# Two-layer transformer trunk with gated FFNs and three-branch token mixing

A Trainium2 kernel in Tile, and a series of changes to it. Each change is traced through the code, then its result is given.

The kernel keeps 256 tokens of width 1024 in the SBUF tile `h` and applies two layers, each an FFN, a mixing block (latent attention, differential attention and pooling) and a second FFN. Weights stream through the `wp` pool, three slots per tag, and `wsplit` splits each, the pool weights excepted, into a float32r high part and a remainder, so that `mm3` forms the products with them from three TensorE matmuls accumulated in PSUM. Each `Norm` holds transposed, gain-scaled activations in `hi` and `lo`, while its per-token factor `r` is applied after the product. Large tiles share seven slots under tag `s8` and three under tag `y`. Semaphores are generated from the reads and writes in code order: a read waits for the writes that stand before it, and a later write waits for the earlier reads and writes of the same bytes, except that two TensorE instructions get queue order only.

## The inputs

The reference program's inputs, by name, type and shape:

~~~text
x: float32 [1, 256, 1024]
positions: int32 [1, 256]
ffn1_norm: float32 [2, 1024]
ffn1_w_gate: float32 [2, 1024, 2816]
ffn1_w_up: float32 [2, 1024, 2816]
ffn1_w_down: float32 [2, 2816, 1024]
mix_norm: float32 [2, 1024]
w_in: float32 [2, 1024, 5536]
mla_q_norm: float32 [2, 256]
mla_w_uq: float32 [2, 256, 768]
mla_kv_norm: float32 [2, 128]
mla_w_ukv: float32 [2, 128, 1024]
diff_lambda_q1: float32 [2, 32]
diff_lambda_k1: float32 [2, 32]
diff_lambda_q2: float32 [2, 32]
diff_lambda_k2: float32 [2, 32]
diff_subln: float32 [2, 64]
pool_w: float32 [2, 4, 128, 128]
pool_b: float32 [2, 4, 128]
pool_scale: float32 [2, 512]
w_branch: float32 [2, 3, 512, 1024]
w_out: float32 [2, 1024, 1024]
ffn2_norm: float32 [2, 1024]
ffn2_w_gate: float32 [2, 1024, 2816]
ffn2_w_up: float32 [2, 1024, 2816]
ffn2_w_down: float32 [2, 2816, 1024]
final_norm: float32 [1024]
~~~

## The kernel

This version passes the check below.

~~~python
import math
from contextlib import ExitStack
import numpy as np
import concourse.bass as bass
import concourse.tile as tile
from concourse import mybir
from concourse.masks import make_identity
from concourse._compat import with_exitstack
F32 = mybir.dt.float32
F32R = mybir.dt.float32r
I32 = mybir.dt.int32
AF = mybir.ActivationFunctionType
ALU = mybir.AluOpType
AX = mybir.AxisListType
P = 128
D = 1024
S = 256
DEPTH = 2
DFF = 2816
EPS = 1e-6
KD = D // P
KF = DFF // P
NH = 8
ROPE_HALF = 16
MLA_SCALE = 96.0 ** -0.5
DIFF_SCALE = 32.0 ** -0.5
NEG = -1e30
C_CQ, C_DQ, C_DK, C_DV, C_P, C_G = 0, 416, 928, 1440, 1952, 2464
SM_F1, SM_MX, SM_F2, SM_QN, SM_KVN, SM_SUB, SM_PB, SM_PS, SM_N = 0, 8, 16, 24, 26, 27, 28, 32, 36
SM_INV = SM_N * DEPTH
SM_RC = SM_INV + ROPE_HALF
SM_DS = SM_RC + 64
SM_SL = SM_DS + 4
SM_W = SM_SL + NH
def ffn_chunks():
    c = 0
    while c < DFF:
        n = min(512, DFF - c)
        yield c, n
        c += n
def plan():
    tiles = []
    def add(name, layer, k, nk, c, nc_):
        tiles.append((name, layer, k, nk, c, nc_))
    def ffn(layer, pre):
        for c, n in ffn_chunks():
            step = 4 if n == 512 else 8
            for w in ("gate", "up"):
                for k in range(0, KD, step):
                    add(f"{pre}_w_{w}", layer, k, step, c, n)
        for half in range(2):
            for k in range(0, KF, 4):
                add(f"{pre}_w_down", layer, k, min(4, KF - k), half * 512, 512)
    for l in range(DEPTH):
        ffn(l, "ffn1")
        for c, n in ((C_CQ, 416), (C_P, 512), (C_DQ, 512)):
            for k in (0, 4):
                add("w_in", l, k, 4, c, n)
        add("mla_w_uq", l, 0, 2, 0, 768)
        add("ukv", l, 0, 1, 0, 1024)
        for c in (C_DK, C_DV):
            for k in (0, 4):
                add("w_in", l, k, 4, c, 512)
        add("pool", l, 0, 4, 0, 128)
        for half in range(2):
            for i in range(3):
                for k in (0, 4):
                    add("w_in", l, k, 4, C_G + i * D + half * 512, 512)
        for half in range(2):
            for i in (2, 0, 1):
                add(f"w_branch{i}", l, 0, 4, half * 512, 512)
        for half in range(2):
            for k in (0, 4):
                add("w_out", l, k, 4, half * 512, 512)
        ffn(l, "ffn2")
    return tiles
@with_exitstack
def trunk(ctx, tc, x, positions, wall, small, lamrow, fnorm, out):
    nc = tc.nc
    offs, off = {}, 0
    for t in plan():
        offs[t] = off
        off += P * t[3] * t[5]
    const = ctx.enter_context(tc.tile_pool(name="const", bufs=1))
    wp = ctx.enter_context(tc.tile_pool(name="wp", bufs=3))
    s8 = ctx.enter_context(tc.tile_pool(name="s8", bufs=1))
    tp = ctx.enter_context(tc.tile_pool(name="tp", bufs=2))
    sp = ctx.enter_context(tc.tile_pool(name="sp", bufs=4))
    pa = ctx.enter_context(tc.tile_pool(name="pa", bufs=4, space=bass.MemoryType.PSUM))
    pt = ctx.enter_context(tc.tile_pool(name="pt", bufs=3, space=bass.MemoryType.PSUM))
    po = ctx.enter_context(tc.tile_pool(name="po", bufs=1, space=bass.MemoryType.PSUM))
    def acc():
        return pa.tile([P, 512], F32, tag="acc", name="acc")
    def trp():
        return pt.tile([P, 512], F32, tag="tr", name="tr")
    def big(shape, dt, name):
        return s8.tile(shape, dt, tag="s8", name=name, bufs=7)
    def big2(shape, dt, name):
        return s8.tile(shape, dt, tag="y", name=name, bufs=3)
    h = const.tile([P, 2, D], F32, name="h")
    ident = const.tile([P, P], F32, name="ident")
    sm = const.tile([P, SM_W], F32, name="sm")
    mhalf = const.tile([P, 16], F32, name="mhalf")
    def load_x(n):
        for t in range(2):
            nc.sync.dma_start(out=h[:, t, n * 512:(n + 1) * 512], in_=x[t * P:(t + 1) * P, n * 512:(n + 1) * 512])
    load_x(0)
    nc.scalar.dma_start(out=sm, in_=small)
    make_identity(nc, ident)
    nc.vector.memset(mhalf, -0.5)
    def col(l, at, n=1):
        return sm[:, l * SM_N + at:l * SM_N + at + n]
    def wsrc(spec):
        _, _, _, nk, _, n = spec
        return wall[offs[spec]:offs[spec] + P * nk * n].rearrange("(p k n) -> p k n", p=P, k=nk)
    def wraw(spec):
        raw = wp.tile([P, spec[3], spec[5]], F32, tag="raw", name="raw")
        nc.sync.dma_start(out=raw, in_=wsrc(spec))
        return raw
    def wsplit(spec):
        _, _, _, nk, _, n = spec
        raw = wp.tile([P, nk, n], F32, tag="raw", name="raw")
        hi = wp.tile([P, nk, n], F32R, tag="hi", name="hi")
        lo = wp.tile([P, nk, n], F32R, tag="lo", name="lo")
        first = offs[spec] < 2 * P * 2048
        step = 1 if first else nk
        for k in range(0, nk, step):
            ks = slice(k, k + step)
            nc.sync.dma_start(out=raw[:, ks], in_=wsrc(spec)[:, ks])
            if offs[spec] == 0 and k == 1:
                load_x(1)
        fl = lambda a: a.rearrange("p k n -> p (k n)")
        rawf, hif, lof = fl(raw), fl(hi), fl(lo)
        step = n if first else nk * n // 2
        for k in range(0, nk * n, step):
            ks = slice(k, k + step)
            nc.scalar.copy(out=hif[:, ks], in_=rawf[:, ks])
            nc.vector.tensor_tensor(out=lof[:, ks], in0=rawf[:, ks], in1=hif[:, ks].bitcast(F32), op=ALU.subtract)
        return hi, lo
    def mm3(ps, lh, ll, rh, rl, start, stop):
        nc.tensor.matmul(ps, lhsT=lh, rhs=rh, start=start, stop=False)
        nc.tensor.matmul(ps, lhsT=lh, rhs=rl, start=False, stop=False)
        nc.tensor.matmul(ps, lhsT=ll, rhs=rh, start=False, stop=stop)
    def gemm_tokens(specs, xh, xl, n, before=None):
        ps = [acc(), acc()]
        last = specs[-1][2] + specs[-1][3] - 1
        for i, spec in enumerate(specs):
            wh, wl = wsplit(spec)
            if before and i == len(specs) - 1:
                before()
            order = [(j, t) for j in range(spec[3]) for t in range(2)]
            if i == len(specs) - 1:
                order.sort(key=lambda jt: jt[1])
            for j, t in order:
                k = spec[2] + j
                if True:
                    tk = slice(t * P, (t + 1) * P)
                    mm3(ps[t][:, :n], xh(k)[:, tk], xl(k)[:, tk], wh[:, j, :], wl[:, j, :], k == 0, k == last)
        return ps
    def rsqrt_mean(dst, src, n):
        nc.vector.tensor_scalar(out=dst, in0=src, scalar1=1.0 / n, scalar2=EPS, op0=ALU.mult, op1=ALU.add)
        nc.gpsimd.tensor_tensor(out=dst, in0=dst, in1=mhalf[:, :dst.shape[1]], op=ALU.pow)
    class Norm:
        def __init__(self, l, at):
            self.l, self.at, self.second = l, at, False
            self.hi = big([P, KD, S], F32R, "uhi")
            self.lo = big([P, KD, S], F32R, "ulo")
            self.ss = sp.tile([P, 2, 2], F32, tag="ss", name="ss", bufs=2)
        def half(self, n, squares=True):
            for j in range(2):
                ps = trp()
                for i in range(2):
                    k = n * 4 + j * 2 + i
                    for t in range(2):
                        nc.tensor.transpose(
                            out=ps[:, (i * 2 + t) * P:(i * 2 + t + 1) * P],
                            in_=h[:, t, k * P:(k + 1) * P], identity=ident)
                for i in range(2):
                    k = n * 4 + j * 2 + i
                    g = col(self.l, self.at + k)
                    src = ps[:, i * S:(i + 1) * S]
                    nc.scalar.activation(out=self.hi[:, k, :], in_=src, func=AF.Identity, scale=g)
                    nc.vector.scalar_tensor_tensor(
                        out=self.lo[:, k, :], in0=src, scalar=g, in1=self.hi[:, k, :].bitcast(F32),
                        op0=ALU.mult, op1=ALU.subtract)
            if squares:
                self.squares(n)
        def squares(self, n):
            if self.second:
                for t in range(2):
                    sq = tp.tile([P, 512], F32, tag="C", name="sq")
                    hs = h[:, t, n * 512:(n + 1) * 512]
                    nc.gpsimd.tensor_tensor(out=sq, in0=hs, in1=hs, op=ALU.mult)
                    nc.vector.tensor_reduce(out=self.ss[:, n, t:t + 1], in_=sq, axis=AX.X, op=ALU.add)
                return
            for t in range(2):
                sq = tp.tile([P, 512], F32, tag="C", name="sq")
                nc.scalar.activation(out=sq, in_=h[:, t, n * 512:(n + 1) * 512], func=AF.Square,
                                     accum_out=self.ss[:, n, t:t + 1])
        def factor(self):
            self.r = sp.tile([P, 2], F32, tag="r", name="r", bufs=2)
            nc.vector.tensor_tensor(out=self.r, in0=self.ss[:, 0, :], in1=self.ss[:, 1, :], op=ALU.add)
            rsqrt_mean(self.r, self.r, D)
        def xh(self, k):
            return self.hi[:, k, :]
        def xl(self, k):
            return self.lo[:, k, :]
    def split_evac(hi, lo, src, scale=None):
        if scale is None:
            nc.scalar.copy(out=hi, in_=src)
            nc.vector.tensor_tensor(out=lo, in0=src, in1=hi.bitcast(F32), op=ALU.subtract)
        else:
            nc.scalar.activation(out=hi, in_=src, func=AF.Identity, scale=scale)
            nc.vector.scalar_tensor_tensor(out=lo, in0=src, scalar=scale, in1=hi.bitcast(F32),
                                           op0=ALU.mult, op1=ALU.subtract)
    def ffn(l, pre, u, following, midway=None):
        ghi = [big([P, 8, S], F32R, "ghi") for _ in range(3)]
        glo = [big2([P, 8, S], F32R, "glo") for _ in range(3)]
        for c, n in ffn_chunks():
            if c == 1024 and midway:
                midway(u.r)
            step = 4 if n == 512 else 8
            ks = range(0, KD, step)
            pg = gemm_tokens([(f"{pre}_w_gate", l, k, step, c, n) for k in ks], u.xh, u.xl, n,
                             (lambda: u.half(1, False)) if u.second else None)
            if c == 0:
                if u.second:
                    u.squares(0)
                    u.squares(1)
                    u.second = False
                u.factor()
            sg = [tp.tile([P, 512], F32, tag="B", name="sg") for _ in range(2)]
            for t in range(2):
                nc.scalar.activation(out=sg[t][:, :n], in_=pg[t][:, :n], func=AF.Silu, scale=u.r[:, t:t + 1])
            pu = gemm_tokens([(f"{pre}_w_up", l, k, step, c, n) for k in ks], u.xh, u.xl, n)
            g = [tp.tile([P, 512], F32, tag="A", name="g", bufs=4) for _ in range(2)]
            for t in range(2):
                nc.vector.scalar_tensor_tensor(out=g[t][:, :n], in0=pu[t][:, :n], scalar=u.r[:, t:t + 1],
                                               in1=sg[t][:, :n], op0=ALU.mult, op1=ALU.mult)
            for j in range(0, n // P, 2):
                ps = trp()
                for i in range(2):
                    for t in range(2):
                        nc.tensor.transpose(out=ps[:, (i * 2 + t) * P:(i * 2 + t + 1) * P],
                                            in_=g[t][:, (j + i) * P:(j + i + 1) * P], identity=ident)
                k = c // P + j
                split_evac(ghi[k // 8][:, k % 8:k % 8 + 2, :].rearrange("p k s -> p (k s)"),
                           glo[k // 8][:, k % 8:k % 8 + 2, :].rearrange("p k s -> p (k s)"), ps)
        nxt = following() if following else None
        for half in range(2):
            pd = gemm_tokens([(f"{pre}_w_down", l, k, min(4, KF - k), half * 512, 512) for k in range(0, KF, 4)],
                             lambda k: ghi[k // 8][:, k % 8, :], lambda k: glo[k // 8][:, k % 8, :], 512)
            for t in range(2):
                hs = h[:, t, half * 512:(half + 1) * 512]
                nc.vector.scalar_tensor_tensor(out=hs, in0=pd[t], scalar=0.5, in1=hs, op0=ALU.mult, op1=ALU.add)
            if nxt:
                nxt.half(half)
            elif l == DEPTH - 1 and pre == "ffn2":
                last_half(half)
        return nxt
    cosk = const.tile([P, 2, ROPE_HALF], F32, name="cosk")
    sink = const.tile([P, 2, ROPE_HALF], F32, name="sink")
    cosq = const.tile([P, 2, ROPE_HALF], F32, name="cosq")
    sinq = const.tile([P, 2, ROPE_HALF], F32, name="sinq")
    mask = const.tile([P, S], F32, name="mask")
    ndist = const.tile([P, 2, S], F32, name="ndist")
    neglam = const.tile([P, DEPTH], F32, name="neglam")
    subc = const.tile([P, DEPTH], F32, name="subc")
    groups = [(0, range(p, NH, 2), P) for p in range(2)]
    groups += [(1, range(p + 4 * j, p + 4 * j + 4, 2), S) for j in range(2) for p in range(2)]
    def tables(after):
        pi = sp.tile([P, 2], I32, tag="pi", name="pi", bufs=1)
        pr = tp.tile([P, S], I32, tag="C", name="pr")
        nc.gpsimd.tensor_copy(out=pi, in_=after)
        nc.gpsimd.tensor_copy(out=pr[:, :2], in_=after)
        nc.scalar.dma_start(out=pi, in_=positions.rearrange("b (t p) -> (b p) t", p=P))
        nc.scalar.dma_start(out=pr, in_=positions.broadcast_to([P, S]))
        part = big([P, 2, 2, S], F32, "part")
        ci = sp.tile([P, 2, 2], I32, tag="ci", name="ci", bufs=1)
        cf = sp.tile([P, 2, 2], F32, tag="cf", name="cf", bufs=1)
        ri = tp.tile([P, 2, S], I32, tag="C", name="ri")
        rf = tp.tile([P, 2, S], F32, tag="B", name="rf")
        for src, di, df in ((pi, ci, cf), (pr, ri, rf)):
            nc.vector.tensor_scalar(out=di[:, 0, :], in0=src, scalar1=12, scalar2=None, op0=ALU.arith_shift_right)
            nc.vector.tensor_scalar(out=di[:, 1, :], in0=src, scalar1=4095, scalar2=None, op0=ALU.bitwise_and)
            nc.vector.tensor_copy(out=df, in_=di)
        for t in range(2):
            nc.vector.tensor_scalar(out=part[:, t, 0, :], in0=rf[:, 0, :], scalar1=cf[:, 0, t:t + 1], scalar2=4096.0,
                                    op0=ALU.subtract, op1=ALU.mult)
            nc.vector.tensor_scalar(out=part[:, t, 1, :], in0=rf[:, 1, :], scalar1=cf[:, 1, t:t + 1], scalar2=None,
                                    op0=ALU.subtract)
            nc.vector.tensor_tensor(out=part[:, t, 0, :], in0=part[:, t, 0, :], in1=part[:, t, 1, :], op=ALU.add)
            nc.vector.scalar_tensor_tensor(out=ndist[:, t, :], in0=part[:, t, 0, :], scalar=-1.0, in1=part[:, t, 0, :],
                                           op0=ALU.mult, op1=ALU.min)
            nc.gpsimd.affine_select(out=ndist[:, t, :], in_=ndist[:, t, :], compare_op=ALU.is_ge, fill=-1e33,
                                    base=t * P, pattern=[[-1, S]], channel_multiplier=1)
        nc.gpsimd.memset(mask, 0.0)
        nc.gpsimd.affine_select(out=mask, in_=mask, compare_op=ALU.is_ge, fill=NEG,
                                base=P, pattern=[[-1, S]], channel_multiplier=1)
        pf = sp.tile([P, 2], F32, tag="pf", name="pf", bufs=1)
        nc.vector.tensor_copy(out=pf, in_=pi)
        ang = sp.tile([P, 2, ROPE_HALF], F32, tag="ang", name="ang", bufs=1)
        kk = sp.tile([P, 2, ROPE_HALF], F32, tag="kk", name="kk", bufs=1)
        for t in range(2):
            nc.vector.tensor_scalar(out=ang[:, t, :], in0=sm[:, SM_INV:SM_INV + ROPE_HALF], scalar1=pf[:, t:t + 1],
                                    scalar2=None, op0=ALU.mult)
        nc.vector.tensor_scalar(out=kk, in0=ang, scalar1=1.0 / (2.0 * math.pi), scalar2=12582912.0,
                                op0=ALU.mult, op1=ALU.add)
        nc.vector.tensor_scalar(out=kk, in0=kk, scalar1=-12582912.0, scalar2=None, op0=ALU.add)
        rest = 2.0 * math.pi
        for bits in (5, 13, 21, 40):
            c = math.floor(rest * 2.0 ** bits) / 2.0 ** bits if bits < 40 else rest
            rest -= c
            nc.vector.scalar_tensor_tensor(out=ang, in0=kk, scalar=-c, in1=ang, op0=ALU.mult, op1=ALU.add)
        lim = 3.1415925
        nc.vector.tensor_scalar(out=ang, in0=ang, scalar1=lim, scalar2=-lim, op0=ALU.min, op1=ALU.max)
        nc.scalar.activation(out=sink, in_=ang, func=AF.Sin)
        nc.scalar.activation(out=kk, in_=ang, func=AF.Abs)
        nc.vector.tensor_scalar(out=kk, in0=kk, scalar1=-1.0, scalar2=math.pi / 2, op0=ALU.mult, op1=ALU.add)
        nc.scalar.activation(out=cosk, in_=kk, func=AF.Sin)
        nc.vector.tensor_scalar(out=sinq, in0=sink, scalar1=MLA_SCALE, scalar2=None, op0=ALU.mult)
        nc.vector.tensor_scalar(out=cosq, in0=cosk, scalar1=MLA_SCALE, scalar2=None, op0=ALU.mult)
        lr = tp.tile([P, DEPTH, 4, 32], F32, tag="C", name="lr")
        nc.scalar.dma_start(out=lr.rearrange("p l f d -> p (l f d)"), in_=lamrow.broadcast_to([P, DEPTH * P]))
        lpr = tp.tile([P, DEPTH, 2, 32], F32, tag="C", name="lpr")
        nc.vector.tensor_tensor(out=lpr, in0=lr[:, :, 0::2, :], in1=lr[:, :, 1::2, :], op=ALU.mult)
        le = sp.tile([P, DEPTH, 2], F32, tag="le", name="le", bufs=1)
        nc.vector.tensor_reduce(out=le, in_=lpr, axis=AX.X, op=ALU.add)
        nc.scalar.activation(out=le, in_=le, func=AF.Exp)
        for l in range(DEPTH):
            li = 0.8 - 0.6 * math.exp(-0.3 * l)
            nc.vector.tensor_tensor(out=neglam[:, l:l + 1], in0=le[:, l, 1:2], in1=le[:, l, 0:1], op=ALU.subtract)
            nc.vector.tensor_scalar(out=neglam[:, l:l + 1], in0=neglam[:, l:l + 1], scalar1=-li, scalar2=None, op0=ALU.add)
            nc.vector.tensor_scalar(out=subc[:, l:l + 1], in0=col(l, SM_SUB), scalar1=1.0 - li, scalar2=None, op0=ALU.mult)
    def rope(eng, dst1, dst2, x1, x2, cos, sin, shape, out_shape=None):
        tmp = [sp.tile(shape, F32, tag="rt", name="rt", bufs=4) for _ in range(4)]
        eng.tensor_tensor(out=tmp[0], in0=x1, in1=cos, op=ALU.mult)
        eng.tensor_tensor(out=tmp[1], in0=x2, in1=sin, op=ALU.mult)
        eng.tensor_tensor(out=tmp[2], in0=x2, in1=cos, op=ALU.mult)
        eng.tensor_tensor(out=tmp[3], in0=x1, in1=sin, op=ALU.mult)
        b = [t.broadcast_to(out_shape) if out_shape else t for t in tmp]
        eng.tensor_tensor(out=dst1, in0=b[0], in1=b[1], op=ALU.subtract)
        eng.tensor_tensor(out=dst2, in0=b[2], in1=b[3], op=ALU.add)
    def mixing(l, u, following):
        wi = lambda c, n: [("w_in", l, k, 4, c, n) for k in (0, 4)]
        ps = gemm_tokens(wi(C_CQ, 416), u.xh, u.xl, 416)
        u.factor()
        dg = tp.tile([P, 2, P], F32, tag="C", name="dg")
        for t in range(2):
            nc.vector.tensor_scalar(out=dg[:, t, :], in0=ident, scalar1=u.r[:, t:t + 1], scalar2=None, op0=ALU.mult)
        prb = trp()
        nc.tensor.matmul(prb[:, :S], lhsT=ones, rhs=dg.rearrange("p t q -> p (t q)"), start=True, stop=True)
        rb = tp.tile([P, S], F32, tag="rb", name="rb", bufs=1)
        nc.vector.tensor_copy(out=rb, in_=prb[:, :S])
        sq2 = sp.tile([P, 2, 2], F32, tag="sq2", name="sq2", bufs=2)
        r2 = sp.tile([P, 2], F32, tag="r2", name="r2", bufs=2)
        nc.vector.tensor_tensor(out=r2, in0=u.r, in1=u.r, op=ALU.mult)
        for t in range(2):
            for i, (a, b) in enumerate(((0, 256), (256, 384))):
                sq = tp.tile([P, 512], F32, tag="C", name="sq")
                nc.scalar.activation(out=sq[:, :b - a], in_=ps[t][:, a:b], func=AF.Square,
                                     accum_out=sq2[:, t, i:i + 1])
            nc.vector.tensor_scalar(out=sq2[:, t, :], in0=sq2[:, t, :], scalar1=r2[:, t:t + 1], scalar2=None, op0=ALU.mult)
        nc.vector.tensor_scalar(out=sq2[:, :, 0], in0=sq2[:, :, 0], scalar1=1.0 / 256, scalar2=EPS, op0=ALU.mult, op1=ALU.add)
        nc.vector.tensor_scalar(out=sq2[:, :, 1], in0=sq2[:, :, 1], scalar1=1.0 / 128, scalar2=EPS, op0=ALU.mult, op1=ALU.add)
        sq2f = sq2.rearrange("p t i -> p (t i)")
        nc.gpsimd.tensor_tensor(out=sq2f, in0=sq2f, in1=mhalf[:, :4], op=ALU.pow)
        cs = []
        for t in range(2):
            nc.vector.tensor_scalar(out=sq2[:, t, :], in0=sq2[:, t, :], scalar1=u.r[:, t:t + 1], scalar2=None, op0=ALU.mult)
            c = tp.tile([P, 512], F32, tag="B", name="c")
            nc.vector.tensor_scalar(out=c[:, :256], in0=ps[t][:, :256], scalar1=sq2[:, t, 0:1], scalar2=None, op0=ALU.mult)
            nc.vector.tensor_scalar(out=c[:, 256:384], in0=ps[t][:, 256:384], scalar1=sq2[:, t, 1:2], scalar2=None, op0=ALU.mult)
            kr = sp.tile([P, 32], F32, tag="kr", name="kr", bufs=2)
            nc.vector.tensor_scalar(out=kr, in0=ps[t][:, 384:416], scalar1=u.r[:, t:t + 1], scalar2=None, op0=ALU.mult)
            krr = c[:, 384:512].rearrange("p (r d) -> p r d", r=4)
            rope(nc.gpsimd, krr[:, :, :16], krr[:, :, 16:], kr[:, :16], kr[:, 16:], cosk[:, t, :], sink[:, t, :], [P, 1, 16], [P, 4, 16])
            cs.append(c)
        cTh = tp.tile([P, 3, S], F32R, tag="cTh", name="cTh", bufs=1)
        cTl = tp.tile([P, 3, S], F32R, tag="cTl", name="cTl", bufs=1)
        q8 = big([P, 8, S], F32, "q8")
        k8 = big([P, 8, S], F32, "k8")
        qT, kT = q8[:96], k8[:96]
        d8 = big([P, 2, 4, S], F32, "d8")
        v8 = big([P, 2, 2, 512], F32, "v8")
        pp = big([P, 2, 4, S], F32, "pp")
        dqT, dkT = d8[:, 0], d8[:, 1]
        pT = pp[:, 0]
        def gemm_dims(c, evac):
            w = [wsplit(spec) for spec in wi(c, 512)]
            for j in range(2):
                ps = acc()
                for i in range(2):
                    m = j * 2 + i
                    for k in range(KD):
                        wh, wl = w[k // 4]
                        mm3(ps[:, i * S:(i + 1) * S], wh[:, k % 4, m * P:(m + 1) * P], wl[:, k % 4, m * P:(m + 1) * P],
                            u.xh(k), u.xl(k), k == 0, k == KD - 1)
                evac(j, ps.rearrange("p (i s) -> p i s", i=2))
        rbb = rb.rearrange("p (o s) -> p o s", o=1).broadcast_to([P, 2, S])
        def scaled(dst, const_):
            def evac(j, ps):
                for i in range(2):
                    nc.vector.scalar_tensor_tensor(out=dst[:, j * 2 + i, :], in0=ps[:, i, :], scalar=const_(j * 2 + i), in1=rb,
                                                   op0=ALU.mult, op1=ALU.mult)
            return evac
        yT = {}
        gemm_dims(C_P, scaled(pT, lambda j: 1.0))
        for j in range(2):
            ptr = trp()
            for i in range(2):
                for t in range(2):
                    nc.tensor.transpose(out=ptr[:, (i * 2 + t) * P:(i * 2 + t + 1) * P],
                                        in_=cs[t][:, (j * 2 + i) * P:(j * 2 + i + 1) * P], identity=ident)
            for i in range(2):
                src = ptr[:, i * S:(i + 1) * S]
                if j * 2 + i < 3:
                    split_evac(cTh[:, j * 2 + i, :], cTl[:, j * 2 + i, :], src, col(l, SM_QN + j * 2 + i))
                else:
                    for e, copy in enumerate((nc.scalar.copy, nc.vector.tensor_copy)):
                        copy(out=k8[64:96, 4 * e:4 * e + 4, :],
                             in_=src[64:96].rearrange("p (o s) -> p o s", o=1).broadcast_to([32, 4, S]))
        gemm_dims(C_DQ, scaled(dqT, lambda j: sm[:, SM_DS + j:SM_DS + j + 1]))
        qns = []
        uqh, uql = wsplit(("mla_w_uq", l, 0, 2, 0, 768))
        for t in range(2):
            cb = cosq[:, t:t + 1, :].broadcast_to([P, 4, 16])
            sb = sinq[:, t:t + 1, :].broadcast_to([P, 4, 16])
            for j in range(2):
                ps = acc()
                for k in range(2):
                    tk, cs_ = slice(t * P, (t + 1) * P), slice(j * 384, (j + 1) * 384)
                    mm3(ps[:, :384], cTh[:, k, tk], cTl[:, k, tk], uqh[:, k, cs_], uql[:, k, cs_], k == 0, k == 1)
                psv = ps[:, :384].rearrange("p (h d) -> p h d", d=96)
                qn = tp.tile([P, 4, 96], F32, tag="qn", name="qn", bufs=4)
                qns.append((t, j, qn))
                qr = sp.tile([P, 4, 32], F32, tag="qr", name="qr", bufs=2)
                nc.scalar.mul(out=qn[:, :, :64], in_=psv[:, :, :64], mul=MLA_SCALE)
                nc.vector.tensor_copy(out=qr, in_=psv[:, :, 64:])
                rope(nc.vector, qn[:, :, 64:80], qn[:, :, 80:], qr[:, :, :16], qr[:, :, 16:], cb, sb, [P, 4, 16])
        kvh, kvl = wsplit(("ukv", l, 0, 1, 0, 1024))
        for j in range(4):
            ps = acc()
            for i in range(2):
                m = j * 2 + i
                cs_ = slice(m * 64, (m + 1) * 64)
                mm3(ps[:64, i * S:(i + 1) * S], kvh[:, 0, cs_], kvl[:, 0, cs_], cTh[:, 2, :], cTl[:, 2, :], True, True)
            nc.vector.tensor_copy(out=kT[:64, 2 * j:2 * j + 2, :].rearrange("p i s -> p (i s)"), in_=ps[:64])
        for t in range(2):
            ps = acc()
            tk = slice(t * P, (t + 1) * P)
            mm3(ps, cTh[:, 2, tk], cTl[:, 2, tk], kvh[:, 0, 512:], kvl[:, 0, 512:], True, True)
            nc.scalar.copy(out=v8[:, 0, t, :], in_=ps)
        for t, j, qn in qns:
            ptr = trp()
            for i in range(4):
                nc.tensor.transpose(out=ptr[:96, i * P:(i + 1) * P], in_=qn[:, i, :], identity=ident)
            nc.vector.tensor_copy(out=qT[:, 4 * j:4 * j + 4, t * P:(t + 1) * P],
                                  in_=ptr[:96].rearrange("p (i q) -> p i q", i=4))
        def scores_mla(g):
            qt, hds, nk = groups[g]
            ps = trp()
            for i, hd in enumerate(hds):
                nc.tensor.matmul(ps[:, i * nk:(i + 1) * nk], lhsT=qT[:, hd, qt * P:(qt + 1) * P], rhs=kT[:, hd, :nk],
                                 start=True, stop=True)
            return ps
        def scores_diff(g, m):
            qt, hds, nk = groups[g]
            ps = trp()
            for i, hd in enumerate(hds):
                a = ((hd % 2) * 2 + m) * 32
                nc.tensor.matmul(ps[:, i * nk:(i + 1) * nk], lhsT=dqT[a:a + 32, hd // 2, qt * P:(qt + 1) * P],
                                 rhs=dkT[a:a + 32, hd // 2, :nk], start=True, stop=True)
            return ps
        def softmax(g, ps, bias, sums, slope):
            qt, hds, nk = groups[g]
            nh = len(hds)
            e = tp.tile([P, 512], F32, tag="A", name="e", bufs=4)
            mx = sp.tile([P, 4], F32, tag="mx", name="mx")
            for i in range(nh):
                sl = slice(i * nk, (i + 1) * nk)
                nc.vector.tensor_tensor_reduce(out=e[:, sl], in0=ps[:, sl], in1=bias, scale=-1.0, scalar=3e38,
                                               op0=ALU.add, op1=ALU.min, accum_out=mx[:, i:i + 1])
            if slope:
                nc.vector.tensor_tensor(out=mx[:, :nh], in0=mx[:, :nh], in1=sm[:, SM_SL + hds[0]:SM_SL + hds[-1] + 1:2],
                                        op=ALU.mult)
            for i, hd in enumerate(hds):
                sl = slice(i * nk, (i + 1) * nk)
                nc.scalar.activation(out=e[:, sl], in_=e[:, sl], func=AF.Exp, bias=mx[:, i:i + 1],
                                     scale=-(2.0 ** -(hd + 1)) if slope else -1.0, accum_out=sums[:, i:i + 1])
            return e
        def attend(g, e, v, o):
            qt, hds, nk = groups[g]
            ptr = trp()
            for j in range(4):
                nc.tensor.transpose(out=ptr[:, j * P:(j + 1) * P], in_=e[:, j * P:(j + 1) * P], identity=ident)
            eT = tp.tile([P, 512], F32, tag="C", name="eT")
            nc.vector.tensor_copy(out=eT, in_=ptr)
            nkt = nk // P
            for i, hd in enumerate(hds):
                for kt in range(nkt):
                    j = i * nkt + kt
                    nc.tensor.matmul(o[:, hd * 64:(hd + 1) * 64], lhsT=eT[:, j * P:(j + 1) * P],
                                     rhs=v[:, kt, hd * 64:(hd + 1) * 64], start=(kt == 0), stop=(kt == nkt - 1))
        def heads(ap):
            return ap.rearrange("p (h d) -> p h d", h=NH)
        def over64(ap):
            return ap.rearrange("p (h o) -> p h o", o=1).broadcast_to([P, NH, 64])
        def finish(branch, qt, o1, scale):
            y = yT[branch]
            ptr = trp()
            for j in range(4):
                nc.tensor.transpose(out=ptr[:, j * P:(j + 1) * P], in_=o1[:, j * P:(j + 1) * P], identity=ident)
            split_evac(y[:, 0, :, qt * P:(qt + 1) * P], y[:, 1, :, qt * P:(qt + 1) * P],
                       ptr.rearrange("p (j q) -> p j q", j=4), scale)
        def normalised(o, sums):
            rs = sp.tile([P, NH], F32, tag="rs", name="rs")
            nc.vector.reciprocal(out=rs, in_=sums)
            o1 = tp.tile([P, 512], F32, tag="B", name="o1")
            nc.vector.tensor_tensor(out=heads(o1), in0=heads(o), in1=over64(rs), op=ALU.mult)
            return o1
        yT[0] = big2([P, 2, 4, S], F32R, "y0")
        late = []
        for qt in range(2):
            o = po.tile([P, 512], F32, tag="o", name="o")
            sums = sp.tile([P, NH], F32, tag="sum", name="sums")
            for g in range(6):
                if groups[g][0] != qt:
                    continue
                _, hds, nk = groups[g]
                hs = slice(hds[0], hds[-1] + 1, 2)
                e = softmax(g, scores_mla(g), mask[:, S - nk:], sums[:, hs], False)
                attend(g, e, v8[:, 0], o)
            late.append((0, qt, normalised(o, sums), None))
            if qt == 1:
                finish(*late.pop(0))
        gemm_dims(C_DK, scaled(dkT, lambda j: 1.0))
        ps = gemm_tokens(wi(C_DV, 512), u.xh, u.xl, 512)
        for t in range(2):
            nc.scalar.activation(out=v8[:, 1, t, :], in_=ps[t], func=AF.Identity, scale=u.r[:, t:t + 1])
        finish(*late.pop(0))
        eng = nc.gpsimd
        for g in range(4):
            src = pT[:, g, :]
            for lev in range(g + 1):
                w = 1 << lev
                dst = pp[:, 1, (g % 2) * 2 + lev % 2, :]
                eng.tensor_tensor(out=dst[:, w:], in0=src[:, w:], in1=src[:, :S - w], op=ALU.add)
                eng.tensor_copy(out=dst[:, :w], in_=src[:, :w])
                src = dst
            w = 2 << g
            rc = sm[:, SM_RC + g * 16:SM_RC + (g + 1) * 16]
            eng.tensor_tensor(out=src[:, :16], in0=src[:, :16], in1=rc, op=ALU.mult)
            eng.tensor_tensor(out=pT[:, g, :16], in0=src[:, :16], in1=pT[:, g, :16], op=ALU.subtract)
            nc.vector.scalar_tensor_tensor(out=pT[:, g, 16:], in0=src[:, 16:], scalar=1.0 / w, in1=pT[:, g, 16:],
                                           op0=ALU.mult, op1=ALU.subtract)
        pw = wraw(("pool", l, 0, 4, 0, 128))
        yT[2] = big2([P, 2, 4, S], F32R, "y2")
        for j in range(2):
            ps = acc()
            for i in range(2):
                g = 2 * j + i
                nc.tensor.matmul(ps[:, i * S:(i + 1) * S], lhsT=pw[:, g, :], rhs=pT[:, g, :], start=True, stop=True)
            y = tp.tile([P, 2, S], F32, tag="C", name="yp")
            for i in range(2):
                g = 2 * j + i
                nc.vector.tensor_scalar(out=y[:, i, :], in0=ps[:, i * S:(i + 1) * S], scalar1=col(l, SM_PB + g),
                                        scalar2=col(l, SM_PS + g), op0=ALU.add, op1=ALU.mult)
            split_evac(yT[2][:, 0, 2 * j:2 * j + 2, :], yT[2][:, 1, 2 * j:2 * j + 2, :], y)
        yT[1] = big2([P, 2, 4, S], F32R, "y1")
        for qt in range(2):
            o = po.tile([P, 512], F32, tag="o", name="o")
            s0 = sp.tile([P, NH], F32, tag="sum", name="s0")
            s1 = sp.tile([P, NH], F32, tag="sum1", name="s1", bufs=2)
            for g in range(6):
                if groups[g][0] != qt:
                    continue
                _, hds, nk = groups[g]
                nh, sl2 = len(hds), slice(hds[0], hds[-1] + 1, 2)
                bs = ndist[:, qt, :nk]
                e0 = softmax(g, scores_diff(g, 0), bs, s0[:, sl2], True)
                e1 = softmax(g, scores_diff(g, 1), bs, s1[:, sl2], True)
                cf = sp.tile([P, 4], F32, tag="cfd", name="cfd")
                nc.vector.reciprocal(out=cf[:, :nh], in_=s1[:, sl2])
                nc.vector.scalar_tensor_tensor(out=cf[:, :nh], in0=s0[:, sl2], scalar=neglam[:, l:l + 1],
                                               in1=cf[:, :nh], op0=ALU.mult, op1=ALU.mult)
                for i in range(nh):
                    sl = slice(i * nk, (i + 1) * nk)
                    nc.vector.scalar_tensor_tensor(out=e0[:, sl], in0=e1[:, sl], scalar=cf[:, i:i + 1], in1=e0[:, sl],
                                                   op0=ALU.mult, op1=ALU.add)
                attend(g, e0, v8[:, 1], o)
            o1 = normalised(o, s0)
            sq = tp.tile([P, 512], F32, tag="C", name="sq")
            nc.gpsimd.tensor_tensor(out=sq, in0=o1, in1=o1, op=ALU.mult)
            hs = sp.tile([P, NH], F32, tag="hs", name="hs")
            nc.vector.tensor_reduce(out=hs, in_=heads(sq), axis=AX.X, op=ALU.add)
            rsqrt_mean(hs, hs, 64)
            nc.gpsimd.tensor_tensor(out=heads(o1), in0=heads(o1), in1=over64(hs), op=ALU.mult)
            late.append((1, qt, o1, subc[:, l:l + 1]))
            if qt == 1:
                finish(*late.pop(0))
        rh = sp.tile([P, 2], F32, tag="rh", name="rh", bufs=2)
        nc.vector.tensor_scalar(out=rh, in0=u.r, scalar1=0.5, scalar2=None, op0=ALU.mult)
        gate = [big([P, 2, D], F32, "gate") for _ in range(3)]
        for half in range(2):
            for i in range(3):
                ps = gemm_tokens(wi(C_G + i * D + half * 512, 512), u.xh, u.xl, 512)
                for t in range(2):
                    nc.scalar.activation(out=gate[i][:, t, half * 512:(half + 1) * 512], in_=ps[t], func=AF.Tanh,
                                         scale=rh[:, t:t + 1])
        def merged(half):
            for j in range(2):
                ptr = trp()
                for i in range(2):
                    for t in range(2):
                        nc.tensor.transpose(out=ptr[:, (i * 2 + t) * P:(i * 2 + t + 1) * P],
                                            in_=m[:, half, t, (2 * j + i) * P:(2 * j + i + 1) * P], identity=ident)
                split_evac(mT[half][:, 0, 2 * j:2 * j + 2, :].rearrange("p k s -> p (k s)"),
                           mT[half][:, 1, 2 * j:2 * j + 2, :].rearrange("p k s -> p (k s)"), ptr, 0.5)
        m = big([P, 2, 2, 512], F32, "m")
        mT = big([P, 2, 4, S], F32R, "mT0"), big([P, 2, 4, S], F32R, "mT1")
        for half in range(2):
            for n, i in enumerate((2, 0, 1)):
                while n == 2 and late:
                    finish(*late.pop(0))
                ps = gemm_tokens([(f"w_branch{i}", l, 0, 4, half * 512, 512)],
                                 lambda k: yT[i][:, 0, k, :], lambda k: yT[i][:, 1, k, :], 512)
                if half and n == 0:
                    merged(0)
                for t in range(2):
                    mh = m[:, half, t, :]
                    gt = gate[i][:, t, half * 512:(half + 1) * 512]
                    if n == 0:
                        nc.vector.scalar_tensor_tensor(out=mh, in0=gt, scalar=1.0, in1=ps[t], op0=ALU.add, op1=ALU.mult)
                    else:
                        tmp = tp.tile([P, 512], F32, tag="C", name="tmp")
                        nc.vector.scalar_tensor_tensor(out=tmp, in0=gt, scalar=1.0, in1=ps[t], op0=ALU.add, op1=ALU.mult)
                        nc.vector.tensor_tensor(out=mh, in0=mh, in1=tmp, op=ALU.add)
        nxt = following()
        for half in range(2):
            ps = gemm_tokens([("w_out", l, k, 4, half * 512, 512) for k in (0, 4)],
                             lambda k: mT[k // 4][:, 0, k % 4, :], lambda k: mT[k // 4][:, 1, k % 4, :], 512,
                             (lambda: merged(1)) if half == 0 else None)
            for t in range(2):
                hs = h[:, t, half * 512:(half + 1) * 512]
                nc.vector.tensor_tensor(out=hs, in0=ps[t], in1=hs, op=ALU.add)
            nxt.half(half)
        return nxt
    ones = const.tile([P, P], F32, name="ones")
    nc.vector.memset(ones, 1.0)
    hf = {}
    def last_half(n):
        if n == 0:
            hf["fn"] = big([P, D], F32, "fn")
            nc.scalar.dma_start(out=hf["fn"], in_=fnorm.broadcast_to([P, D]))
            hf["ss"] = sp.tile([P, 2, 2], F32, tag="ss", name="ss", bufs=2)
            hf["o"] = big([P, 2, D], F32, "of")
            hf["r"] = sp.tile([P, 2], F32, tag="r", name="r", bufs=2)
        ss, o = hf["ss"], hf["o"]
        ns = slice(n * 512, (n + 1) * 512)
        for t in range(2):
            sq = tp.tile([P, 512], F32, tag="C", name="sq")
            nc.scalar.activation(out=sq, in_=h[:, t, ns], func=AF.Square, accum_out=ss[:, n, t:t + 1])
        r = hf["r"]
        if n == 0:
            nc.vector.tensor_scalar(out=r, in0=ss[:, 0, :], scalar1=1.0 / D, scalar2=EPS, op0=ALU.mult, op1=ALU.add)
        else:
            nc.vector.scalar_tensor_tensor(out=r, in0=ss[:, 1, :], scalar=1.0 / D, in1=r, op0=ALU.mult, op1=ALU.add)
            nc.gpsimd.tensor_tensor(out=r, in0=r, in1=mhalf[:, :2], op=ALU.pow)
        for t in range(2):
            nc.vector.tensor_tensor(out=o[:, t, ns], in0=h[:, t, ns], in1=hf["fn"][:, ns], op=ALU.mult)
        if n == 1:
            for t in range(2):
                rt = r[:, t:t + 1]
                nc.vector.tensor_scalar(out=o[:, t, :512], in0=o[:, t, :512], scalar1=rt, scalar2=None, op0=ALU.mult)
                nc.scalar.activation(out=o[:, t, 512:], in_=o[:, t, 512:], func=AF.Identity, scale=rt)
                (nc.sync, nc.scalar)[t].dma_start(out=out[t * P:(t + 1) * P, :], in_=o[:, t, :])
    u = Norm(0, SM_F1)
    u.half(0, False)
    u.second = True
    for l in range(DEPTH):
        u = ffn(l, "ffn1", u, lambda: Norm(l, SM_MX), tables if l == 0 else None)
        u = mixing(l, u, lambda: Norm(l, SM_F2))
        u = ffn(l, "ffn2", u, (lambda: Norm(l + 1, SM_F1)) if l + 1 < DEPTH else None)
def packed_weights(inputs):
    arrays = {k: inputs[k] for k in ("ffn1_w_gate", "ffn1_w_up", "ffn1_w_down", "w_in", "mla_w_uq", "w_out",
                                     "ffn2_w_gate", "ffn2_w_up", "ffn2_w_down")}
    ukv = inputs["mla_w_ukv"].reshape(DEPTH, P, NH, 2, 64)
    arrays["ukv"] = ukv.transpose(0, 1, 3, 2, 4).reshape(DEPTH, P, 1024)
    arrays["pool"] = inputs["pool_w"].reshape(DEPTH, 4 * P, P)
    for i in range(3):
        arrays[f"w_branch{i}"] = inputs["w_branch"][:, i]
    parts = []
    for name, l, k, nk, c, n in plan():
        block = arrays[name][l, k * P:(k + nk) * P, c:c + n]
        parts.append(block.reshape(nk, P, n).transpose(1, 0, 2).reshape(-1))
    return np.concatenate(parts)
def packed_small(inputs):
    small = np.zeros((P, SM_W), np.float32)
    for l in range(DEPTH):
        b = l * SM_N
        for at, name in ((SM_F1, "ffn1_norm"), (SM_MX, "mix_norm"), (SM_F2, "ffn2_norm"), (SM_QN, "mla_q_norm"),
                         (SM_KVN, "mla_kv_norm"), (SM_PB, "pool_b"), (SM_PS, "pool_scale")):
            v = inputs[name][l].reshape(-1, P)
            small[:, b + at:b + at + v.shape[0]] = v.T
        small[:64, b + SM_SUB] = inputs["diff_subln"][l]
        small[64:, b + SM_SUB] = inputs["diff_subln"][l]
    small[:, SM_INV:SM_INV + ROPE_HALF] = np.float32(10000.0) ** (-np.arange(ROPE_HALF, dtype=np.float32) / ROPE_HALF)
    for j in range(4):
        small[:64, SM_DS + j] = np.float32(DIFF_SCALE) * np.float32(2.0) ** (2 * j + 1)
        small[64:, SM_DS + j] = np.float32(DIFF_SCALE) * np.float32(2.0) ** (2 * j + 2)
    small[:, SM_SL:SM_SL + NH] = np.float32(2.0) ** -np.arange(1, NH + 1)
    for g in range(4):
        small[:, SM_RC + g * 16:SM_RC + (g + 1) * 16] = np.float32(1) / np.minimum(np.arange(16) + 1, 2 << g).astype(np.float32)
    return small
def kernel(**inputs):
    import concourse.bacc as bacc
    from concourse.bass_utils import run_bass_kernel_spmd
    inputs = {k: np.asarray(v) for k, v in inputs.items()}
    arrays = {
        "x": np.ascontiguousarray(inputs["x"].reshape(S, D)),
        "positions": np.ascontiguousarray(inputs["positions"].reshape(1, S)),
        "wall": packed_weights(inputs),
        "small": packed_small(inputs),
        "lamrow": np.concatenate([inputs[f"diff_lambda_{n}"][l] for l in range(DEPTH) for n in ("q1", "k1", "q2", "k2")]).reshape(1, -1),
        "fnorm": np.ascontiguousarray(inputs["final_norm"].reshape(1, D)),
    }
    nc = bacc.Bacc("TRN2", target_bir_lowering=False, num_devices=1)
    aps = [nc.dram_tensor(k, a.shape, mybir.dt.from_np(a.dtype), kind="ExternalInput").ap() for k, a in arrays.items()]
    out = nc.dram_tensor("out", (S, D), F32, kind="ExternalOutput").ap()
    with tile.TileContext(nc) as tc:
        trunk(tc, *aps, out)
    r = run_bass_kernel_spmd(nc, [arrays], core_ids=[0])
    return r.results[0]["out"].reshape(1, S, D)
~~~

## The check

Each version is built for the chip and then run in the instruction-level simulator with its race detector on. The run must end, and the outputs must be finite and agree with the reference within bounds. A version can fail by a data race (a PSUM bank conflict among them), a semaphore race, a deadlock, NaN or inf, wrong values, a read of memory that it has not written, or a refusal by the build. The simulator fills memory that was never written with NaN and refuses most reads of bytes that still belong to an earlier tile. Tile gives a tile its slot at its first write; tiles of one tag take their slots in the order in which the code first writes them, while other ready work may be reordered; a deadlock over slots is found when the kernel is built.

## Change 1, to the kernel above

~~~diff
--- before.py
+++ after.py
@@ -75,7 +75,7 @@
         ffn(l, "ffn2")
     return tiles
 @with_exitstack
-def trunk(ctx, tc, x, positions, wall, small, lamrow, fnorm, out):
+def trunk(ctx, tc, x, xt, positions, wall, small, lamrow, fnorm, out):
     nc = tc.nc
     offs, off = {}, 0
     for t in plan():
@@ -101,11 +101,11 @@
     ident = const.tile([P, P], F32, name="ident")
     sm = const.tile([P, SM_W], F32, name="sm")
     mhalf = const.tile([P, 16], F32, name="mhalf")
-    def load_x(n):
-        for t in range(2):
-            nc.sync.dma_start(out=h[:, t, n * 512:(n + 1) * 512], in_=x[t * P:(t + 1) * P, n * 512:(n + 1) * 512])
-    load_x(0)
     nc.scalar.dma_start(out=sm, in_=small)
+    xT = s8.tile([P, KD, S], F32, tag="s8", name="xT", bufs=7)
+    def load_xT(k):
+        nc.sync.dma_start(out=xT[:, k:k + 2], in_=xt[k * P:(k + 2) * P].rearrange("(k p) s -> p k s", p=P))
+    load_xT(0)
     make_identity(nc, ident)
     nc.vector.memset(mhalf, -0.5)
     def col(l, at, n=1):
@@ -127,8 +127,8 @@
         for k in range(0, nk, step):
             ks = slice(k, k + step)
             nc.sync.dma_start(out=raw[:, ks], in_=wsrc(spec)[:, ks])
-            if offs[spec] == 0 and k == 1:
-                load_x(1)
+            if offs[spec] == 0 and k < 3:
+                load_xT(2 * k + 2)
         fl = lambda a: a.rearrange("p k n -> p (k n)")
         rawf, hif, lof = fl(raw), fl(hi), fl(lo)
         step = n if first else nk * n // 2
@@ -162,11 +162,11 @@
         nc.gpsimd.tensor_tensor(out=dst, in0=dst, in1=mhalf[:, :dst.shape[1]], op=ALU.pow)
     class Norm:
         def __init__(self, l, at):
-            self.l, self.at, self.second = l, at, False
+            self.l, self.at = l, at
             self.hi = big([P, KD, S], F32R, "uhi")
             self.lo = big([P, KD, S], F32R, "ulo")
             self.ss = sp.tile([P, 2, 2], F32, tag="ss", name="ss", bufs=2)
-        def half(self, n, squares=True):
+        def half(self, n):
             for j in range(2):
                 ps = trp()
                 for i in range(2):
@@ -183,16 +183,14 @@
                     nc.vector.scalar_tensor_tensor(
                         out=self.lo[:, k, :], in0=src, scalar=g, in1=self.hi[:, k, :].bitcast(F32),
                         op0=ALU.mult, op1=ALU.subtract)
-            if squares:
-                self.squares(n)
+            self.squares(n)
+        def first(self):
+            for k in range(KD):
+                g = col(self.l, self.at + k)
+                nc.vector.tensor_scalar(out=self.hi[:, k, :], in0=xT[:, k, :], scalar1=g, scalar2=None, op0=ALU.mult)
+                nc.vector.scalar_tensor_tensor(out=self.lo[:, k, :], in0=xT[:, k, :], scalar=g,
+                                               in1=self.hi[:, k, :].bitcast(F32), op0=ALU.mult, op1=ALU.subtract)
         def squares(self, n):
-            if self.second:
-                for t in range(2):
-                    sq = tp.tile([P, 512], F32, tag="C", name="sq")
-                    hs = h[:, t, n * 512:(n + 1) * 512]
-                    nc.gpsimd.tensor_tensor(out=sq, in0=hs, in1=hs, op=ALU.mult)
-                    nc.vector.tensor_reduce(out=self.ss[:, n, t:t + 1], in_=sq, axis=AX.X, op=ALU.add)
-                return
             for t in range(2):
                 sq = tp.tile([P, 512], F32, tag="C", name="sq")
                 nc.scalar.activation(out=sq, in_=h[:, t, n * 512:(n + 1) * 512], func=AF.Square,
@@ -221,13 +219,14 @@
                 midway(u.r)
             step = 4 if n == 512 else 8
             ks = range(0, KD, step)
-            pg = gemm_tokens([(f"{pre}_w_gate", l, k, step, c, n) for k in ks], u.xh, u.xl, n,
-                             (lambda: u.half(1, False)) if u.second else None)
+            pg = gemm_tokens([(f"{pre}_w_gate", l, k, step, c, n) for k in ks], u.xh, u.xl, n)
             if c == 0:
-                if u.second:
-                    u.squares(0)
-                    u.squares(1)
-                    u.second = False
+                if l == 0 and pre == "ffn1":
+                    for n_ in range(2):
+                        for t in range(2):
+                            cs_ = slice(n_ * 512, (n_ + 1) * 512)
+                            nc.sync.dma_start(out=h[:, t, cs_], in_=x[t * P:(t + 1) * P, cs_])
+                        u.squares(n_)
                 u.factor()
             sg = [tp.tile([P, 512], F32, tag="B", name="sg") for _ in range(2)]
             for t in range(2):
@@ -676,8 +675,7 @@
                 nc.scalar.activation(out=o[:, t, 512:], in_=o[:, t, 512:], func=AF.Identity, scale=rt)
                 (nc.sync, nc.scalar)[t].dma_start(out=out[t * P:(t + 1) * P, :], in_=o[:, t, :])
     u = Norm(0, SM_F1)
-    u.half(0, False)
-    u.second = True
+    u.first()
     for l in range(DEPTH):
         u = ffn(l, "ffn1", u, lambda: Norm(l, SM_MX), tables if l == 0 else None)
         u = mixing(l, u, lambda: Norm(l, SM_F2))
@@ -719,6 +717,7 @@
     inputs = {k: np.asarray(v) for k, v in inputs.items()}
     arrays = {
         "x": np.ascontiguousarray(inputs["x"].reshape(S, D)),
+        "xt": np.ascontiguousarray(inputs["x"].reshape(S, D).T),
         "positions": np.ascontiguousarray(inputs["positions"].reshape(1, S)),
         "wall": packed_weights(inputs),
         "small": packed_small(inputs),
~~~

The change feeds the first norm from a host-transposed copy of `x`, loaded in pieces into `xT` and split on the vector engine by `first`, and moves the loads of `h` behind the first gate product. Two things are to be checked: whether each slice of `xT` that `first` reads is written by a `load_xT` earlier in code order, and whether both halves of `h` are loaded before `squares` reads them.

`load_xT(0)` stands before `make_identity` and writes `xT[:, 0:2]`. The other three loads, `load_xT(2 * k + 2)` for `k` = 0, 1 and 2, stand in `wsplit` under `offs[spec] == 0`. They are emitted only when `ffn` requests its first gate tile through `gemm_tokens`. `u.first()` stands right after `u = Norm(0, SM_F1)`, ahead of the layer loop that calls `ffn`, and its `for k in range(KD)` reads all eight chunks at once.

A read waits only for writes that precede it in code. Chunks 0 and 1 have one. At `k` = 2 the `tensor_scalar` with `in0=xT[:, k, :]` has none, and the load of chunks 2 and 3 is a later write that must itself wait for this read. Six of the eight chunks are in that position.

For `h`, each pass over `n_` issues both `t` loads of its half before `u.squares(n_)`, so that place holds. The read of the unwritten `xT[:, 2, :]` stands ahead of this code and waits for none of it.

Verdict: it reads memory that it has not written, or goes out of bounds.

Result: the version read memory that it had not written, or went out of bounds.

~~~text
RuntimeError: Attempt to read data for sbuf tensor xT_84 (id: 10) accessed memory that's uninitialized
~~~

## Change 2, to the kernel above

~~~diff
--- before.py
+++ after.py
@@ -271,8 +271,8 @@
     def tables(after):
         pi = sp.tile([P, 2], I32, tag="pi", name="pi", bufs=1)
         pr = tp.tile([P, S], I32, tag="C", name="pr")
-        nc.gpsimd.tensor_copy(out=pi, in_=after)
-        nc.gpsimd.tensor_copy(out=pr[:, :2], in_=after)
+        nc.gpsimd.tensor_copy(out=pi, in_=after.bitcast(I32))
+        nc.gpsimd.tensor_copy(out=pr[:, :2], in_=after.bitcast(I32))
         nc.scalar.dma_start(out=pi, in_=positions.rearrange("b (t p) -> (b p) t", p=P))
         nc.scalar.dma_start(out=pr, in_=positions.broadcast_to([P, S]))
         part = big([P, 2, 2, S], F32, "part")
@@ -552,8 +552,8 @@
             rc = sm[:, SM_RC + g * 16:SM_RC + (g + 1) * 16]
             eng.tensor_tensor(out=src[:, :16], in0=src[:, :16], in1=rc, op=ALU.mult)
             eng.tensor_tensor(out=pT[:, g, :16], in0=src[:, :16], in1=pT[:, g, :16], op=ALU.subtract)
-            nc.vector.scalar_tensor_tensor(out=pT[:, g, 16:], in0=src[:, 16:], scalar=1.0 / w, in1=pT[:, g, 16:],
-                                           op0=ALU.mult, op1=ALU.subtract)
+            eng.tensor_scalar(out=src[:, 16:], in0=src[:, 16:], scalar1=1.0 / w, scalar2=None, op0=ALU.mult)
+            eng.tensor_tensor(out=pT[:, g, 16:], in0=src[:, 16:], in1=pT[:, g, 16:], op=ALU.subtract)
         pw = wraw(("pool", l, 0, 4, 0, 128))
         yT[2] = big2([P, 2, 4, S], F32R, "y2")
         for j in range(2):
~~~

The change copies `after` into `pi` and `pr` as raw 32-bit integers, and splits the pooling tail's fused vector operation into an in-place scale and a subtraction on GpSimd. Two things are to be checked: whether the `positions` DMAs replace all copied bits in `pi` and `pr` before they are used, and whether each column of `src` is scaled exactly once before `pT` is subtracted from it.

`pi` is `[P, 2]`, and its DMA writes `positions.rearrange("b (t p) -> (b p) t", p=P)`, which is 128 by 2. `pr` is `[P, S]`, and its DMA writes a 128 by 256 broadcast, covering the two columns that the copy touched. The first readers, the shift and the mask by 4095, stand after both DMAs, as does the copy into `pf`. Each DMA waits for the copy that wrote its tile, and each reader waits for the DMA, so no bit of `after` survives, whatever integer it represents.

After the levels, `src` holds window sums of width `w = 2 << g`. Columns 0 to 15 are multiplied by `rc`, and columns 16 to 255 by `1.0 / w`. The two ranges are disjoint and make up all 256 columns, so each is scaled once before its own subtraction. `w` is 2, 4, 8 or 16, so the separate multiply is exact and the operand order matches the fused form.

All operands lie in SBUF and keep their partitions. The generated dependencies order the subtraction behind the scale, and the pool matmul's read of `pT` behind the subtraction.

Verdict: it passes the check.

Result: the version passed the check.

## Change 3, to the kernel above

~~~diff
--- before.py
+++ after.py
@@ -75,7 +75,7 @@
         ffn(l, "ffn2")
     return tiles
 @with_exitstack
-def trunk(ctx, tc, x, positions, wall, small, lamrow, fnorm, out):
+def trunk(ctx, tc, x, xt, positions, wall, small, lamrow, fnorm, out):
     nc = tc.nc
     offs, off = {}, 0
     for t in plan():
@@ -101,11 +101,8 @@
     ident = const.tile([P, P], F32, name="ident")
     sm = const.tile([P, SM_W], F32, name="sm")
     mhalf = const.tile([P, 16], F32, name="mhalf")
-    def load_x(n):
-        for t in range(2):
-            nc.sync.dma_start(out=h[:, t, n * 512:(n + 1) * 512], in_=x[t * P:(t + 1) * P, n * 512:(n + 1) * 512])
-    load_x(0)
     nc.scalar.dma_start(out=sm, in_=small)
+    xT = s8.tile([P, KD, S], F32, tag="s8", name="xT", bufs=7)
     make_identity(nc, ident)
     nc.vector.memset(mhalf, -0.5)
     def col(l, at, n=1):
@@ -127,8 +124,8 @@
         for k in range(0, nk, step):
             ks = slice(k, k + step)
             nc.sync.dma_start(out=raw[:, ks], in_=wsrc(spec)[:, ks])
-            if offs[spec] == 0 and k == 1:
-                load_x(1)
+            if offs[spec] == 0 and k < 3:
+                u.first(2 * k + 2)
         fl = lambda a: a.rearrange("p k n -> p (k n)")
         rawf, hif, lof = fl(raw), fl(hi), fl(lo)
         step = n if first else nk * n // 2
@@ -162,11 +159,11 @@
         nc.gpsimd.tensor_tensor(out=dst, in0=dst, in1=mhalf[:, :dst.shape[1]], op=ALU.pow)
     class Norm:
         def __init__(self, l, at):
-            self.l, self.at, self.second = l, at, False
+            self.l, self.at = l, at
             self.hi = big([P, KD, S], F32R, "uhi")
             self.lo = big([P, KD, S], F32R, "ulo")
             self.ss = sp.tile([P, 2, 2], F32, tag="ss", name="ss", bufs=2)
-        def half(self, n, squares=True):
+        def half(self, n):
             for j in range(2):
                 ps = trp()
                 for i in range(2):
@@ -183,16 +180,15 @@
                     nc.vector.scalar_tensor_tensor(
                         out=self.lo[:, k, :], in0=src, scalar=g, in1=self.hi[:, k, :].bitcast(F32),
                         op0=ALU.mult, op1=ALU.subtract)
-            if squares:
-                self.squares(n)
+            self.squares(n)
+        def first(self, k0):
+            nc.sync.dma_start(out=xT[:, k0:k0 + 2], in_=xt[k0 * P:(k0 + 2) * P].rearrange("(k p) s -> p k s", p=P))
+            for k in range(k0, k0 + 2):
+                g = col(self.l, self.at + k)
+                nc.vector.tensor_scalar(out=self.hi[:, k, :], in0=xT[:, k, :], scalar1=g, scalar2=None, op0=ALU.mult)
+                nc.vector.scalar_tensor_tensor(out=self.lo[:, k, :], in0=xT[:, k, :], scalar=g,
+                                               in1=self.hi[:, k, :].bitcast(F32), op0=ALU.mult, op1=ALU.subtract)
         def squares(self, n):
-            if self.second:
-                for t in range(2):
-                    sq = tp.tile([P, 512], F32, tag="C", name="sq")
-                    hs = h[:, t, n * 512:(n + 1) * 512]
-                    nc.gpsimd.tensor_tensor(out=sq, in0=hs, in1=hs, op=ALU.mult)
-                    nc.vector.tensor_reduce(out=self.ss[:, n, t:t + 1], in_=sq, axis=AX.X, op=ALU.add)
-                return
             for t in range(2):
                 sq = tp.tile([P, 512], F32, tag="C", name="sq")
                 nc.scalar.activation(out=sq, in_=h[:, t, n * 512:(n + 1) * 512], func=AF.Square,
@@ -221,13 +217,14 @@
                 midway(u.r)
             step = 4 if n == 512 else 8
             ks = range(0, KD, step)
-            pg = gemm_tokens([(f"{pre}_w_gate", l, k, step, c, n) for k in ks], u.xh, u.xl, n,
-                             (lambda: u.half(1, False)) if u.second else None)
+            pg = gemm_tokens([(f"{pre}_w_gate", l, k, step, c, n) for k in ks], u.xh, u.xl, n)
             if c == 0:
-                if u.second:
-                    u.squares(0)
-                    u.squares(1)
-                    u.second = False
+                if l == 0 and pre == "ffn1":
+                    for n_ in range(2):
+                        for t in range(2):
+                            cs_ = slice(n_ * 512, (n_ + 1) * 512)
+                            nc.sync.dma_start(out=h[:, t, cs_], in_=x[t * P:(t + 1) * P, cs_])
+                        u.squares(n_)
                 u.factor()
             sg = [tp.tile([P, 512], F32, tag="B", name="sg") for _ in range(2)]
             for t in range(2):
@@ -676,8 +673,7 @@
                 nc.scalar.activation(out=o[:, t, 512:], in_=o[:, t, 512:], func=AF.Identity, scale=rt)
                 (nc.sync, nc.scalar)[t].dma_start(out=out[t * P:(t + 1) * P, :], in_=o[:, t, :])
     u = Norm(0, SM_F1)
-    u.half(0, False)
-    u.second = True
+    u.first(0)
     for l in range(DEPTH):
         u = ffn(l, "ffn1", u, lambda: Norm(l, SM_MX), tables if l == 0 else None)
         u = mixing(l, u, lambda: Norm(l, SM_F2))
@@ -719,6 +715,7 @@
     inputs = {k: np.asarray(v) for k, v in inputs.items()}
     arrays = {
         "x": np.ascontiguousarray(inputs["x"].reshape(S, D)),
+        "xt": np.ascontiguousarray(inputs["x"].reshape(S, D).T),
         "positions": np.ascontiguousarray(inputs["positions"].reshape(1, S)),
         "wall": packed_weights(inputs),
         "small": packed_small(inputs),
~~~

The change builds the first norm's `hi` and `lo` from a host-transposed `x`, two chunks at a time, with `first` called once up front and three times from `wsplit`. Two things are to be checked: whether the four calls of `first` write all eight chunks before the gate matmuls read them, and whether `u` inside `wsplit` names the first norm whenever `u.first` is called.

`u.first(0)` loads and splits chunks 0 and 1. The plan's first tile, `ffn1_w_gate` of layer 0 with `k` = 0 and four chunks, is the only one with `offs[spec] == 0`. Its `wsplit` steps by one, so `k` = 0, 1, 2 call `u.first` with 2, 4 and 6. Each call issues its DMA and then reads exactly the two chunks it loaded. `gemm_tokens` calls `wsplit(spec)` before that tile's `mm3` calls, so all eight chunks of `hi` and `lo` have writers ahead of the first gate matmul, and the matmuls wait for them.

`wsplit` has no local `u`; it reads the variable of `trunk`. That is set by `u = Norm(0, SM_F1)` and first rebound when `ffn(l, "ffn1", u, ...)` returns. The single qualifying call happens inside that first `ffn`, so the name still denotes the first norm. The local boolean `first` does not hide the attribute `u.first`.

`h` is no longer needed for transposes here, and both `t` loads of each half precede `u.squares(n_)`. `xT` takes an `s8` slot ahead of `hi` and `lo`; with `part` and the three `ghi` tiles that makes seven, and `xT`, `hi` and `lo` are last read before the next norm's tiles are first written, so their slots come free.

Verdict: it passes the check.

Result: the version passed the check.

## Change 4, on top of change 3

~~~diff
--- before.py
+++ after.py
@@ -103,6 +103,9 @@
     mhalf = const.tile([P, 16], F32, name="mhalf")
     nc.scalar.dma_start(out=sm, in_=small)
     xT = s8.tile([P, KD, S], F32, tag="s8", name="xT", bufs=7)
+    def load_xT(k):
+        nc.sync.dma_start(out=xT[:, k:k + 2], in_=xt[k * P:(k + 2) * P].rearrange("(k p) s -> p k s", p=P))
+    load_xT(0)
     make_identity(nc, ident)
     nc.vector.memset(mhalf, -0.5)
     def col(l, at, n=1):
~~~

The change adds a helper `load_xT` and calls it once, before `make_identity`, to load chunks 0 and 1 of `xT`, which `u.first(0)` also loads. Two things are to be checked: whether the two DMAs into `xT[:, 0:2]` are ordered with each other and with the vector reads, and whether the earlier first write of `xT` leaves a workable order of slots under tag `s8`.

`load_xT(0)` and the DMA in `u.first(0)` both write `xT[:, 0:2]` from the same 256 rows of `xt`. Sharing the sync queue would not order them: the Trainium skill, page "DMA: Bandwidth & Descriptors", states that only a completion semaphore does. The second DMA overlaps an earlier write, so a wait on the first one's completion is generated. The vector reads of chunks 0 and 1 follow the second DMA in code and wait for it. Nothing reads `xT` between the two.

Tag `s8` has seven slots. `xT` was already first written ahead of `hi` and `lo`, and no other `s8` tile is written between `load_xT(0)` and `u.first(0)`. The first writes therefore run `xT`, `uhi`, `ulo`, `ghi[0]`, `part`, `ghi[1]`, `ghi[2]`, which fills seven slots.

The eighth and ninth are the next norm's `hi` and `lo`, written by `nxt.half(0)` after the first down product. By then `xT` has had its last read in `u.first(6)`, and the old `uhi` and `ulo` theirs in the last up product. None of those reads depends on the new tiles, so the slots come free.

Verdict: it passes the check.

Result: the version passed the check.

## Change 5, to the kernel above

~~~diff
--- before.py
+++ after.py
@@ -221,13 +221,14 @@
                 midway(u.r)
             step = 4 if n == 512 else 8
             ks = range(0, KD, step)
-            pg = gemm_tokens([(f"{pre}_w_gate", l, k, step, c, n) for k in ks], u.xh, u.xl, n,
-                             (lambda: u.half(1, False)) if u.second else None)
+            pg = gemm_tokens([(f"{pre}_w_gate", l, k, step, c, n) for k in ks], u.xh, u.xl, n)
             if c == 0:
-                if u.second:
-                    u.squares(0)
-                    u.squares(1)
-                    u.second = False
+                if l == 0 and pre == "ffn1":
+                    for n_ in range(2):
+                        for t in range(2):
+                            cs_ = slice(n_ * 512, (n_ + 1) * 512)
+                            nc.sync.dma_start(out=h[:, t, cs_], in_=x[t * P:(t + 1) * P, cs_])
+                        u.squares(n_)
                 u.factor()
             sg = [tp.tile([P, 512], F32, tag="B", name="sg") for _ in range(2)]
             for t in range(2):
~~~

The change drops the `before` callback and the reset of `u.second` from the first gate product, and afterwards loads `h` from `x` again, half by half, ahead of `squares`. Two things are to be checked: whether the second loads of `h` are ordered against its earlier readers and the `squares` that follow, and whether chunks 4 to 7 of `u.hi` and `u.lo` are written before the gate matmuls read them.

`load_x(0)` and `load_x(1)` still fill `h`, and `u.half(0, False)` transposes columns 0 to 511 of it. The new DMAs write the same bytes again, so they wait for the first loads and for those transposes. Each `u.squares(n_)` follows both `t` loads of its half. `u.second` stays true, so it takes the GpSimd path, whose read waits for the loads. The first place holds.

`half(n)` writes chunks `n * 4` to `n * 4 + 3` of `hi` and `lo`. For the first norm the code now contains one call, `u.half(0, False)`, covering chunks 0 to 3; the calls `nxt.half(half)` belong to other `Norm` objects. `u.squares` writes only `sq` and `ss`. Chunks 4 to 7 thus have no writer at all.

The gate product at `c` = 0 uses two tiles, with `k` = 0 and `k` = 4. The first reads chunks 0 to 3. The second begins with `j` = 0, `t` = 0, and the first matmul of `mm3` takes `xh(4)[:, 0:128]` as `lhsT`. This reads unwritten bytes of `uhi`, two matmuls before the equally unwritten `ulo` would be reached.

Verdict: it reads memory that it has not written, or goes out of bounds.

Result: the version read memory that it had not written, or went out of bounds.

~~~text
RuntimeError: Attempt to read data for sbuf tensor uhi_101 (id: 19) accessed memory that's uninitialized
~~~
